# A change to a kernel

A Trainium2 kernel in raw Bass for eight cores. Each change is traced through the code before it is run; then its result is given, and at the end why.

## The inputs

From the reference program:

~~~python
D_MODEL = 1024
BATCH = 8
SEQ = 2048
DEPTH = 2
CHUNK = 64
Q_BLOCK = 128
N_A = DEPTH // 2
N_B = DEPTH - N_A
CONV_W = 3
N_HEADS = 8
QK_NOPE = 128
QK_ROPE = 64
V_HEAD = 128
Q_LORA = 384
KV_LORA = 256
D_FF = 2816
ROPE_THETA = 10000.0
EPS = 1e-6
NEG_INF = -1e30
MAX_POS_OFFSET = 8192
kernel_name = 'yoco_shortconv_mla_convffn'
def setup_inputs(seed: int = 0) -> dict:
    key = jax.random.key(seed)
    ks = jax.random.split(key, 32)
    f32 = jnp.float32
    resid = (2 * DEPTH) ** -0.5
    def w(k, shape, fan_in, extra=1.0):
        return jax.random.normal(k, shape, f32) * (fan_in ** -0.5) * extra
    def gain(k, shape):
        return 1.0 + 0.02 * jax.random.normal(k, shape, f32)
    x = jax.random.normal(ks[0], (BATCH, SEQ, D_MODEL), f32)
    offsets = jax.random.randint(ks[1], (BATCH, 1), 0, MAX_POS_OFFSET, dtype=jnp.int32)
    positions = offsets + jnp.arange(SEQ, dtype=jnp.int32)[None, :]
    return {
        'x': x,
        'positions': positions,
        'attn_norm': gain(ks[2], (DEPTH, D_MODEL)),
        'ffn_norm': gain(ks[3], (DEPTH, D_MODEL)),
        'final_norm': gain(ks[4], (D_MODEL,)),
        'sc_w_in': w(ks[5], (N_A, D_MODEL, 3 * D_MODEL), D_MODEL),
        'sc_conv_w': w(ks[6], (N_A, CONV_W, D_MODEL), CONV_W),
        'sc_w_out': w(ks[7], (N_A, D_MODEL, D_MODEL), D_MODEL, resid),
        'kv_in_norm': gain(ks[8], (D_MODEL,)),
        'w_dkv': w(ks[9], (D_MODEL, KV_LORA), D_MODEL),
        'kv_latent_norm': gain(ks[10], (KV_LORA,)),
        'w_kr': w(ks[11], (D_MODEL, QK_ROPE), D_MODEL),
        'w_uk': w(ks[12], (KV_LORA, N_HEADS * QK_NOPE), KV_LORA),
        'w_uv': w(ks[13], (KV_LORA, N_HEADS * V_HEAD), KV_LORA),
        'w_dq': w(ks[14], (N_B, D_MODEL, Q_LORA), D_MODEL),
        'q_latent_norm': gain(ks[15], (N_B, Q_LORA)),
        'w_uq': w(ks[16], (N_B, Q_LORA, N_HEADS * (QK_NOPE + QK_ROPE)), Q_LORA),
        'w_o': w(ks[17], (N_B, N_HEADS * V_HEAD, D_MODEL), N_HEADS * V_HEAD, resid),
        'ffn_w_up': w(ks[18], (DEPTH, D_MODEL, 2 * D_FF), D_MODEL),
        'ffn_conv_w': w(ks[19], (DEPTH, CONV_W, D_FF), CONV_W),
        'ffn_conv_b': 0.02 * jax.random.normal(ks[20], (DEPTH, D_FF), f32),
        'ffn_w_down': w(ks[21], (DEPTH, D_FF, D_MODEL), D_FF, resid),
    }
~~~

## The kernel

This version passes the check below. Parts that the changes do not touch are left out, as marked.

~~~python
import contextlib
import math
import numpy as np
import concourse.bass as bass
import concourse.mybir as mybir
from concourse.bass_utils import run_bass_kernel_spmd
F32 = mybir.dt.float32
BF16 = mybir.dt.bfloat16
I32 = mybir.dt.int32
ALU = mybir.AluOpType
AF = mybir.ActivationFunctionType
S = 2048
D = 1024
NTT = 4
TT = 512
DFF = 2816
NHC = 22
GRP = 4
NHEAD = 8
EPS = 1e-6
SCALE = 192.0 ** -0.5
TWO_PI = 2.0 * math.pi
PI_LIM = 3.1415925
K = 1024
VW = 130
HSLOT = 12 * K + 16 * VW * 2
C_ATTN = 0
C_FFN = 16
C_FINAL = 32
C_KVIN = 40
C_KVLAT = 48
C_QLAT = 50
C_SCW = 56
C_FCW = 80
C_FCB = 212
C_INVF = 256
C_SIGN = 257
C_BIAS = 258
C_NCOL = 264
GROUPS = [(g0, min(g0 + GRP, NHC)) for g0 in range(0, NHC, GRP)]
LASTG = len(GROUPS) - 1
class Signal:
    def __init__(self, sem, known):
        self.sem = sem
        self.known = known
        self.value = 0
        self.after = {}
    def up(self, event, by=1):
        self.value += by
        assert event not in self.after, event
        self.after[event] = self.value
        return self.sem, by
    def at(self, event):
        return self.sem, (0 if self.known is None else self.known[event])
class Engine:
    def __init__(self, q):
        self.q = q
        self.seen = {}
    def wait_ge(self, sem, value):
        if value > self.seen.get(sem.name, 0):
            self.q.wait_ge(sem, value)
            self.seen[sem.name] = value
class Banks:
    def __init__(self):
        self.bank = {}
        self.before = {}
        self.holder = {}
        self.rings = {}
    def ring(self, name, ids):
        self.rings[name] = [list(ids), 0]
    def resize(self, name, n):
        ids, i = self.rings[name]
        b = ids[(i - 1) % len(ids)] if i else -1
        self.rings[name] = [list(range(n)), (b + 1) % n if b < n else 0]
    def take(self, name, product):
        r = self.rings[name]
        b = r[0][r[1] % len(r[0])]
        r[1] += 1
        self.bank[product] = b
        self.before[product] = self.holder.get(b)
        self.holder[b] = product
def closing(nm, n):
    out = [[] for _ in range(n)]
    out[0] = [("sq", nm, 6, 2), ("sqm", nm, 4, 2)]
    out[1] = [("sqm", nm, 6, 2)]
    out[2] = [("fin", nm)]
    for c in range(8):
        out[3 + c * (n - 3) // 8].append(("sc", nm, c))
    return out
def plan():
    steps = []
    bk = Banks()
    for name, ids in (("mb", range(6)), ("nb", (6, 7)), ("s", (0, 1, 2)), ("o", (3, 4, 5)), ("m7", (6, 7))):
        bk.ring(name, ids)
    ring = {"main": "mb"}
    def put(*some):
        for st in some:
            kind = st[0]
            if kind == "sqm":
                if st[2] == 0:
                    bk.take("mb" if st[1][0] in ("lq", "lk") else "nb", ("norm", st[1]))
            elif kind in ("unit", "oc", "up", "down", "lat", "kr", "krj"):
                bk.take("mb", st)
            elif kind in ("qx", "qn", "kn", "qp", "vh", "turn"):
                bk.take(ring["main"], st)
            elif kind == "score":
                bk.take("s", st)
            elif kind == "pv" and st[3] == 0:
                bk.take("o", ("o",) + st[1:3] + (0,))
                bk.take("o", ("o",) + st[1:3] + (1,))
            steps.append(st)
    def fill(lists, i):
        if i < len(lists):
            put(*lists[i])
    def squares(nm):
        return [("sq", nm, c, 2) for c in (0, 2, 4, 6)]
    def sums(nm):
        return [("sqm", nm, c, 2) for c in (0, 2, 4, 6)]
    def scales(nm):
        return [("sc", nm, c) for c in range(8)]
    def opened(nm):
        return [[("sq", nm, 6, 2), ("sqm", nm, 4, 2)], [("sqm", nm, 6, 2)], [("fin", nm)] + scales(nm)]
    def out_tiles(which, tt, nm, beside=()):
        for oc in range(8):
            put(("oc", which, oc, tt))
            fill(beside, oc)
            if oc in (3, 5, 7):
                put(("sq", nm, oc - 3, 2))
            if oc in (5, 7):
                put(("sqm", nm, oc - 5, 2))
    def unit(j, tt, beside=()):
        for gi in range(3):
            put(("unit", j, tt, gi))
            fill(beside, gi)
        put(("conv", j, tt))
    def beside_units(nm):
        q, m, sc = squares(nm), sums(nm), scales(nm)
        if nm == ("n0", 1):
            return [[], [[], q[0:2], q[2:4] + m[0:2]], [m[2:4], [("fin", nm)], sc[0:3]], [sc[3:6], sc[6:8]]]
        return [[q[0:1], q[1:2] + m[0:1], q[2:3] + m[1:2]], [q[3:4] + m[2:3], m[3:4], [("fin", nm)]],
                [sc[0:3], sc[3:6], sc[6:8]], []]
# ... lines 142 to 144 left out
    for tt in range(3):
# ... lines 146 to 154 left out
        for tt in range(NTT):
# ... lines 156 to 159 left out
    def proj_stage(which, n):
        for tt in range(NTT):
            out_tiles(which, tt, (n, tt), closing((n, tt - 1), 8) if tt else ())
    def ffn(l, first, opening):
        fillers = []
        lag = []
        def up(j, tt, downs=()):
            put(("up", l, j, tt, 0))
            if opening:
                put(*opening.pop(0))
            put(("up", l, j, tt, 1))
            if opening:
                put(*opening.pop(0))
            put(("taps", l, j, tt))
            while lag:
                put(lag.pop(0))
            gate = ("gate", l, j, tt)
            if downs:
                put(*downs)
                put(gate)
            else:
                lag.append(gate)
            for _ in range(2):
                if fillers:
                    put(fillers.pop(0))
        put(("dn", l, 0), ("dn", l, 1))
        for gi in range(LASTG + 1):
            g0, g1 = GROUPS[gi]
            if l == 0 and gi in (0, 1, 2):
                put(("stage", gi))
            if l == 0 and gi == 3:
                fillers.extend(("rot", tt, i) for tt in range(NTT) for i in range(9))
            todo = [("down", l, gi - 1, tt, oc) for tt in range(NTT) for oc in range(8)] if 0 < gi < LASTG else []
            per = len(todo) // ((g1 - g0) * NTT)
            for j in range(g0, g1):
                for tt in range(NTT):
                    ds, todo = todo[:per], todo[per:]
                    if (j, tt) == (0, 0):
                        put(("edge", l))
                        up(0, 0)
                    else:
                        up(j, tt, ds)
                    if (j, tt) == (0, 1):
                        bk.resize("mb", 8)
                if j + 3 < NHC:
                    put(("wup", l, j + 3))
            if 0 < gi < LASTG:
                put(("dn", l, gi + 1))
        put(*fillers)
        put(*lag)
        bk.resize("mb", 6)
    put(*[("wup", 0, j) for j in range(3)])
    proj_stage("w_out", "n1")
    ffn(0, True, opened(("n1", 3)))
    def kvq(tt, beside):
        for i, c in enumerate((2, 3, 4, 0, 1)):
            put(("lat", tt, c))
            fill(beside, i)
        put(("kr", tt), ("table", tt))
        fill(beside, 5)
        q, k = ("lq", tt), ("lk", tt)
        return [[("sq", q, 0, 2)], [("sq", q, 2, 1), ("sqm", q, 0, 2), ("krj", tt)],
                [("sq", k, 0, 2), ("sqm", q, 2, 1)], [("fin", q), ("sqm", k, 0, 2)],
                [("fin", k), ("sc", q, 0), ("sc", q, 1)], [("sc", q, 2), ("sc", k, 0), ("sc", k, 1)]]
    put(("sin",), ("wa", "uk"))
    out_tiles("down0", 0, ("n2", 0))
    out_tiles("down0", 1, ("n2", 1), closing(("n2", 0), 8))
    out_tiles("down0", 2, ("n2", 2), closing(("n2", 1), 8))
    lat = kvq(0, closing(("n2", 2), 6))
    out_tiles("down0", 3, ("n2", 3), lat)
    put(("wa", "uq", 0), ("wa", "qr", 0), ("wa", "uv"), ("wa", "uq", 1), ("wa", "qr", 1))
    lat = kvq(1, closing(("n2", 3), 6))
    lat = kvq(2, lat)
    lat = kvq(3, lat)
    def head_pieces(hd):
        pair, out = (hd + 1) // 2, []
        for tt in range(NTT):
            some = [(kind, hd, tt) for kind in ("qn", "kn", "vh")]
            if hd == 0:
                some = [("qx", 0, tt)] + some[:2] + [("qp", 0, tt)] + some[2:]
            elif pair < NHEAD // 2 and tt // 2 == (hd + 1) % 2:
                some = [("qx", pair, tt)] + some[:2] + [("qp", pair, tt)] + some[2:]
            out += some
        if hd + 2 < NHEAD:
            out.append(("wa", "uq", hd + 2))
        if hd in (0, 2):
            out.append(("wa", "qr", hd // 2 + 2))
        return out
    put(("blank", 0))
    for i, p in enumerate(head_pieces(0)):
        put(p)
        fill(lat, i)
    put(("blank", 1))
    blocks = [(hd, qt, kb) for hd in range(NHEAD) for qt in range(NTT) for kb in range(4 * qt + 4)]
    ring["main"] = "m7"
    look = 2
    pieces, turns = [], []
    for j in range(look):
        put(("score",) + blocks[j])
    for i, (hd, qt, kb) in enumerate(blocks):
        if qt == 0 and kb == 0:
            put(*pieces)
            pieces = head_pieces(hd + 1) if hd + 1 < NHEAD else []
            start, n_pieces = i, len(pieces)
            if hd == NHEAD - 1:
                put(*[("wo", oc) for oc in range(8)])
                put(*[("wup", 1, j) for j in range(3)])
        if i + look < len(blocks):
            if blocks[i + look][0] != hd:
                put(*pieces)
                pieces = []
            put(("score",) + blocks[i + look])
        if pieces and (i - start) * n_pieces >= (n_pieces - len(pieces)) * 37:
            put(pieces.pop(0))
        put(("pv", hd, qt, kb))
        if turns and i >= turns[0][0]:
            put(turns.pop(0)[1])
        if kb == 4 * qt + 1:
            put(("even", hd, qt, 0))
        elif kb == 4 * qt + 3:
            put(("even", hd, qt, 1))
            turns.append((i + 2, ("turn", hd, qt)))
    put(*[st for _, st in turns])
    proj_stage("w_o", "n3")
    ffn(1, False, opened(("n3", 3)))
    for tt in range(NTT):
        out_tiles("down1", tt, ("n4", tt), closing(("n4", tt - 1), 8) if tt else ())
        if tt:
            put(("store", tt - 1))
    for some in opened(("n4", 3)):
        put(*some)
    put(("last store",))
    return steps, bk
def build_once(known):
    nc = bass.Bass("TRN2", target_bir_lowering=False)
    steps, bk = plan()
    def dram(name, shape, dt, kind="ExternalInput"):
        return nc.dram_tensor(name, shape, dt, kind=kind).ap()
    xT_d = dram("xT", [NTT, 128, 8 * TT], F32)
    pos_d = dram("pos", [128, S], I32)
    cst_d = dram("cst", [128, C_NCOL], F32)
# ... lines 301 to 312 left out
    wo_d = dram("w_o", [8, 128, 8 * 128], F32)
    out_d = dram("outT", [NTT, 128, 8 * TT], F32, kind="ExternalOutput")
    with contextlib.ExitStack() as stack:
        class Mem:
            def __init__(self, name, nbytes):
                h = stack.enter_context(nc.sbuf_tensor("sb_" + name, [128, nbytes // 2], BF16))
                self.view = {BF16: h[:, :], F32: h[:, :].bitcast(F32), I32: h[:, :].bitcast(I32)}
            def at(self, off, n, dt=BF16, p0=0, p1=128):
                sz = 2 if dt == BF16 else 4
                return self.view[dt][p0:p1, off // sz: off // sz + n]
        hbuf = Mem("h", 64 * K)
        A = Mem("A", 32 * K)
        B = Mem("B", 2 * HSLOT + 2 * VW)
# ... lines 326 to 330 left out
        E = Mem("E", 18 * K)
# ... lines 332 to 336 left out
        banks = [stack.enter_context(nc.psum_tensor("ps%d" % i, [128, TT], F32)) for i in range(8)]
        def signal(name):
            sig = Signal(stack.enter_context(nc.semaphore(name)), None if known is None else known[name])
            signals[name] = sig
            return sig
        signals = {}
        pe_done = signal("pe_done")
        act_done = signal("act_done")
        dve_done = signal("dve_done")
        pool_done = signal("pool_done")
        cst_in, cb_in, pos_in = signal("cst_in"), signal("cb_in"), signal("pos_in")
        x_in = [signal("x0_in_%d" % i) for i in range(4)] + [signal("x%d_in" % t) for t in range(1, NTT)]
        win_in = [signal("win_in_%d" % i) for i in range(4)]
        wout_in = signal("wout_in")
        wup_in = [signal("wup_in_%d" % i) for i in range(3)]
        dn_in = [signal("wdown_in_%d" % i) for i in range(2)]
        kvst_in = [signal("stage_in_%d" % i) for i in range(3)]
        wuk_in, wuv_in = signal("wuk_in"), signal("wuv_in")
        wuq_in = [signal("wuq_in_%d" % i) for i in range(2)]
        wqr_in = [signal("wqr_in_%d" % i) for i in range(2)]
        sin_moved = [signal("sin_moved_%d" % t) for t in range(NTT)]
        cos_moved = [signal("cos_moved_%d" % t) for t in range(NTT)]
        kr_moved = signal("kr_moved")
        wo_in = [signal("wo_in_%d" % i) for i in range(8)]
        out_done = signal("out_done")
        def ccol(i):
            return cst.at(4 * i, 1, F32)
        ccol_eps = ccol(C_NCOL - 1)
        ones = cb.at(0, 128)
        Jm = cb.at(256, 128)
        ident = cb.at(512, 128)
        swap = cb.at(768, 128)
        def bank(product, lo=0, hi=TT, p0=0, p1=128):
            return banks[bk.bank[product]][p0:p1, lo:hi]
        def H(c, tt, n=1):
            return hbuf.at((tt * 8 + c) * 2 * K, n * TT, F32)
        def As(c, tt):
            return A.at((tt * 8 + c) * K, TT)
        def Bs(r, tt):
            return B.at((r * 4 + tt) * K, TT)
        def win_slot(j):
            i = (0, 1, 2, 3, 0, 1, 0, 1)[j]
            return i, (W2.at(0, 3072), W2.at(6 * K, 3072), W3.at(0, 3072), W3.at(6 * K, 3072))[i]
        def panel(oc):
            return W4.at(oc * 2 * K, 1024)
        def up_slot(j):
            return W3.at((j % 3) * 4 * K, 2048)
        def dn_slot(gi):
            g0, g1 = GROUPS[gi]
            return W4.at((gi % 2) * 8 * K, (g1 - g0) * 1024).rearrange("p (j n) -> p j n", j=g1 - g0)
        def ab(j, tt):
            return Bs(((j // GRP) % 2) * 4 + j % GRP, tt)
        def T0(tt):
            return W2.at(tt * 2 * K, TT, F32)
# ... lines 391 to 398 left out
        def wuq_slot(hd):
            return W4.at(4 * K + (hd % 2) * 768, 384).rearrange("p (k n) -> p k n", k=3)
        def wqr_slot(pair):
            return W4.at(4 * K + 1536 + (pair % 2) * 768, 384).rearrange("p (k n) -> p k n", k=3)
        def sines(tt):
            return A.at((tt * 8 + 6) * K, TT, F32)
        def qcos(tt):
            return E.at((10 + 2 * (tt % 2)) * K, TT, F32)
        def qsin(tt):
            return E.at((16 + tt % 2) * K, TT)
        def qrope(pair, lo, n):
            return B.at((pair % 2) * HSLOT + 8 * K + 32 * VW + 2 * lo, n)
        def krope(hd, lo, n):
            return W1.at(2 * lo, n) if hd % 2 else W2.at(8 * K + 2 * lo, n)
        def ckv(c, tt):
            return Dg.at((c * 4 + tt) * K, TT)
        def cq(c, tt):
            return W3.at((c * 4 + tt) * K, TT)
        def kr(tt, p1=128):
            return W2.at(8 * K + tt * K, TT, BF16, 0, p1)
        def raw(tt, c, n=1):
            return (E.at(c * 2 * K, n * TT, F32), B.at(HSLOT + 2 * c * K, n * TT, F32))[tt % 2]
        def HB(hd, r, lo, n, p0=0, p1=128):
            return B.at((hd % 2) * HSLOT + r * 4 * K + 2 * lo, n, BF16, p0, p1)
        def values(hd):
            return B.at((hd % 2) * HSLOT + 8 * K, 16 * VW).rearrange("p (b n) -> p b n", b=16)
        def values_first(hd):
            at = (hd % 2) * HSLOT // 2 + 4 * K
            v = B.view[BF16]
            return bass.AP(v.tensor, v.offset + at, [list(v.ap[0]), [HSLOT - at, 2], [1, 129]])
        def flat_out(hd, qt, qb=0, n=4):
            return E.at(8 * K + ((hd * NTT + qt) % 2) * K + qb * 256, n * 128)
        def pt(i):
            return E.at(i * K, TT)
        def nsrc(nm, c, n=1):
            st, tt = nm
            return raw(tt, 2 + c, n) if st == "lq" else raw(tt, c, n) if st == "lk" else H(c, tt, n)
        def ndst(nm, c):
            st, tt = nm
            return cq(c, tt) if st == "lq" else ckv(c, tt) if st == "lk" else H(c, tt) if st == "n4" else As(c, tt)
        def ninv(nm):
            return {"lq": B.at(HSLOT + 11 * K, TT, F32), "lk": B.at(HSLOT + 13 * K, TT, F32)}.get(nm[0], rsb.at(0, TT, F32))
        N_CHUNKS = {"lq": 3, "lk": 2}
        N_FEAT = {"lq": 384.0, "lk": 256.0}
        N_GAIN = {"n0": C_ATTN, "n1": C_FFN, "n2": None, "n3": C_FFN + 8, "n4": C_FINAL, "lq": C_QLAT, "lk": C_KVLAT}
        sq_no = {}
        for st in steps:
            if st[0] == "sq":
                sq_no[st] = len(sq_no)
        sq_of = {i: st for st, i in sq_no.items()}
        def sq_slot(st):
            return sq.at((sq_no[st] % 2) * 2 * K, st[3] * TT)
        def drained(product):
            on_act = act_done.known is not None and ("read", product) in act_done.known
            return (act_done if on_act else dve_done).at(("read", product))
        exp_no = {}
        for st in steps:
            if st[0] == "pv":
                exp_no[st] = len(exp_no)
        p_slot, p_before, p_last, n_full = {}, {}, {}, 0
        for st in exp_no:
            d = st[3] - 4 * st[2]
            p_slot[st] = n_full % 3 if d < 0 else 3 + d
            n_full += d < 0
            p_before[st] = p_last.get(p_slot[st])
            p_last[p_slot[st]] = st
        def tensor(q):
            pe = Engine(q)
            def bank_free(product):
                if bk.before[product] is not None:
                    pe.wait_ge(*drained(bk.before[product]))
            for st in steps:
                kind = st[0]
                if kind == "sqm":
                    _, nm, c0, n = st
                    product = ("norm", nm)
                    if c0 == 0:
                        pe.wait_ge(*cb_in.at("cb"))
                        bank_free(product)
                    pe.wait_ge(*act_done.at(("sq",) + st[1:]))
                    for i in range(n):
                        ins = q.matmul(bank(product), ones, sq_slot(("sq",) + st[1:])[:, i * TT:(i + 1) * TT],
                                       start=(c0 + i == 0), stop=(c0 + i == N_CHUNKS.get(nm[0], 8) - 1))
                    ins.then_inc(*pe_done.up(st))
                elif kind == "unit":
# ... lines 484 to 486 left out
                    pe.wait_ge(*win_in[slot].at(j))
                    bank_free(st)
                    for k in range(8):
                        pe.wait_ge(*dve_done.at(("sc", ("n0", tt), k)))
                        ins = q.matmul(bank(st), wv[:, k, (1, 2, 0)[gi], :], As(k, tt), start=(k == 0), stop=(k == 7))
                    ins.then_inc(*pe_done.up(st))
                elif kind == "oc" and st[1] in ("w_out", "w_o"):
                    _, which, oc, tt = st
                    wv = panel(oc).rearrange("p (k n) -> p k n", k=8)
                    if which == "w_out":
                        pe.wait_ge(*wout_in.at("w_out"))
                    else:
                        pe.wait_ge(*wo_in[oc].at("w_o"))
                    bank_free(st)
                    for k in range(8):
                        if which == "w_out":
                            src = Bs(k, tt)
                            pe.wait_ge(*dve_done.at(("z", k, tt)))
                        else:
                            src = As(k, tt)
                            pe.wait_ge(*dve_done.at(("read", ("turn", k, tt))))
                        ins = q.matmul(bank(st), wv[:, k, :], src, start=(k == 0), stop=(k == 7))
                    ins.then_inc(*pe_done.up(st))
                elif kind == "up":
                    _, l, j, tt, half = st
                    wv = up_slot(j).rearrange("p (k t n) -> p k t n", k=8, t=2)
                    pe.wait_ge(*wup_in[j % 3].at((l, j)))
                    bank_free(st)
                    for k in range(8):
                        pe.wait_ge(*dve_done.at(("sc", (("n1", "n3")[l], tt), k)))
                        ins = q.matmul(bank(st), wv[:, k, half, :], As(k, tt), start=(k == 0), stop=(k == 7))
                    ins.then_inc(*pe_done.up(st))
                elif kind == "down" or kind == "oc":
# ... lines 520 to 522 left out
                    else:
                        _, which, oc, tt = st
                        l = int(which[-1])
                        gis = (LASTG - 1, LASTG)
                    bank_free(st)
                    todo = [(gi, j) for gi in gis for j in range(*GROUPS[gi])]
                    for gi, j in todo:
# ... lines 530 to 533 left out
                    ins.then_inc(*pe_done.up(st))
                elif kind in ("lat", "kr"):
                    tt = st[1]
                    bank_free(st)
                    pe.wait_ge(*pool_done.at(("fold", "kr" if kind == "kr" else "dq" if st[2] >= 2 else "dkv", 7)))
                    for k in range(8):
# ... lines 540 to 543 left out
                        else:
                            w = wdkv[:, k, st[2] * 128:(st[2] + 1) * 128]
                        pe.wait_ge(*dve_done.at(("sc", ("n2", tt), k)))
                        ins = q.matmul(bank(st), w, As(k, tt), start=(k == 0), stop=(k == 7))
                    ins.then_inc(*pe_done.up(st))
                elif kind == "krj":
                    bank_free(st)
                    pe.wait_ge(*dve_done.at(("read", ("kr", st[1]))))
                    q.matmul(bank(st), Jm, RTk, start=True, stop=True).then_inc(*pe_done.up(st))
                elif kind == "qp":
                    bank_free(st)
                    pe.wait_ge(*dve_done.at(("read", ("qx",) + st[1:])))
                    q.matmul(bank(st), swap, qsin(st[2]), start=True, stop=True).then_inc(*pe_done.up(st))
                elif kind in ("qx", "qn"):
                    _, which, tt = st
# ... lines 559 to 565 left out
                    for k in range(3):
                        pe.wait_ge(*dve_done.at(("sc", ("lq", tt), k)))
                        ins = q.matmul(bank(st), wq[:, k, :], cq(k, tt), start=(k == 0), stop=(k == 2))
                    ins.then_inc(*pe_done.up(st))
                elif kind == "kn":
# ... lines 571 to 573 left out
                    for k in range(2):
                        pe.wait_ge(*dve_done.at(("sc", ("lk", tt), k)))
                        ins = q.matmul(bank(st), wukv[:, k, hd * 128:(hd + 1) * 128], ckv(k, tt),
                                       start=(k == 0), stop=(k == 1))
                    ins.then_inc(*pe_done.up(st))
                elif kind == "vh":
                    _, hd, tt = st
                    pe.wait_ge(*wuv_in.at("w_uv"))
                    pe.wait_ge(*dve_done.at(("sc", ("lk", tt), 1)))
                    bank_free(st)
                    for b4 in range(4):
# ... lines 585 to 588 left out
                elif kind == "score":
                    _, hd, qt, kb = st
                    c0 = max(0, 128 * (kb - 4 * qt))
                    pe.wait_ge(*dve_done.at(("read", ("kn", hd, kb // 4))))
                    if hd == 0:
                        pe.wait_ge(*dve_done.at(("read", ("krj", kb // 4))))
                    elif hd == 1:
                        pe.wait_ge(*pool_done.at("zero odd kr"))
                        pe.wait_ge(*kr_moved.at("kr"))
                    pe.wait_ge(*dve_done.at(("read", ("qn", hd, qt))))
                    pe.wait_ge(*dve_done.at(("read", ("qp", hd // 2, qt))))
                    bank_free(st)
                    q.matmul(bank(st, c0), HB(hd, 1, kb * 128, 128), HB(hd, 0, qt * TT + c0, TT - c0),
                             start=True, stop=False)
                    q.matmul(bank(st, c0), krope(hd, kb * 128, 128), qrope(hd // 2, qt * TT + c0, TT - c0),
                             start=False, stop=True).then_inc(*pe_done.up(st))
                elif kind == "pv":
                    _, hd, qt, kb = st
                    c0 = max(0, 128 * (kb - 4 * qt))
                    pe.wait_ge(*dve_done.at(("read", ("vh", hd, kb // 4))))
                    pe.wait_ge(*act_done.at(st))
                    for qb in range(c0 // 128, 4):
                        o = ("o", hd, qt, qb // 2)
                        if kb == 0 and qb % 2 == 0:
                            bank_free(o)
                        lo = (qb % 2) * 129
                        p = pt(p_slot[st])[:, qb * 128:(qb + 1) * 128]
                        if kb == 0 and qb % 2 == 0:
                            ins = q.matmul(bank(o, 0, 258), p, values_first(hd), start=True, stop=False)
                        else:
                            ins = q.matmul(bank(o, lo, lo + 129), p, values(hd)[:, kb, 0:129], start=False,
                                           stop=(qb % 2 == 1 and kb == 4 * qt + qb))
                    ins.then_inc(*pe_done.up(st))
                elif kind == "turn":
                    _, hd, qt = st
                    bank_free(st)
                    for qb in range(4):
                        pe.wait_ge(*dve_done.at(("read", ("o", hd, qt, qb // 2))))
                        ins = q.matmul(bank(st, qb * 128, (qb + 1) * 128), flat_out(hd, qt, qb, 1), ident,
                                       start=True, stop=True)
                    ins.then_inc(*pe_done.up(st))
        def scalar(q):
            act = Engine(q)
            for st in steps:
                kind = st[0]
                if kind == "sq":
                    _, nm, c0, n = st
                    if sq_no[st] >= 2:
                        act.wait_ge(*pe_done.at(("sqm",) + sq_of[sq_no[st] - 2][1:]))
                    for c in range(c0, c0 + n):
                        if nm[0] == "n0":
                            act.wait_ge(*(x_in[c // 2].at("x") if nm[1] == 0 else x_in[3 + nm[1]].at("x")))
                        elif nm[0] == "lq":
                            act.wait_ge(*act_done.at(("read", ("lat", nm[1], 2 + c))))
                        elif nm[0] == "lk":
                            act.wait_ge(*act_done.at(("read", ("lat", nm[1], c))))
                        else:
                            which = {"n1": "w_out", "n2": "down0", "n3": "w_o", "n4": "down1"}[nm[0]]
                            act.wait_ge(*dve_done.at(("read", ("oc", which, c, nm[1]))))
                    q.activation(out=sq_slot(st), in_=nsrc(nm, c0, n), func=AF.Square).then_inc(*act_done.up(st))
                elif kind == "fin":
                    nm = st[1]
                    last = [s_ for s_ in sq_no if s_[1] == nm][-1]
                    before = fin_before.get(st)
                    act.wait_ge(*pe_done.at(("sqm",) + last[1:]))
                    act.wait_ge(*dve_done.at("eps"))
                    if before is not None:
                        act.wait_ge(*dve_done.at(("sc", before, N_CHUNKS.get(before[0], 8) - 1)))
                    q.activation(out=ninv(nm), in_=bank(("norm", nm)), func=AF.Ln, bias=ccol_eps,
                                 scale=1.0 / N_FEAT.get(nm[0], float(D))).then_inc(*act_done.up(("read", ("norm", nm))))
                    act.wait_ge(*act_done.at(("read", ("norm", nm))))
                    q.activation(out=ninv(nm), in_=ninv(nm), func=AF.Exp, scale=-0.5).then_inc(*act_done.up(st))
# ... lines 661 to 685 left out
                elif kind == "lat":
                    _, tt, c = st
                    if tt >= 2:
                        act.wait_ge(*dve_done.at(("sc", ("lq", tt - 2), c - 2) if c >= 2 else ("sc", ("lk", tt - 2), c)))
                    act.wait_ge(*pe_done.at(st))
                    q.copy(out=raw(st[1], st[2]), in_=bank(st)).then_inc(*act_done.up(("read", st)))
# ... lines 692 to 710 left out
        for st in steps:
# ... lines 712 to 716 left out
        for st in steps:
# ... lines 718 to 724 left out
        def vector(q):
# ... lines 726 to 729 left out
            def add_to_h(product, oc, tt):
                dve.wait_ge(*pe_done.at(product))
                if ("h", oc, tt) in dve_done.after:
                    dve.wait_ge(dve_done.sem, dve_done.after[("h", oc, tt)])
                q.tensor_tensor(out=H(oc, tt), in0=bank(product), in1=H(oc, tt), op=ALU.add).then_inc(
                    *dve_done.up(("read", product)))
                dve_done.after[("h", oc, tt)] = dve_done.value
            def evict(product, dst, p1=128):
                dve.wait_ge(*pe_done.at(product))
                q.tensor_copy(out=dst, in_=bank(product, 0, TT, 0, p1)).then_inc(*dve_done.up(("read", product)))
            for st in steps:
# ... lines 741 to 815 left out
                elif kind == "rot":
# ... lines 817 to 830 left out
                    elif i == 1:
                        ins = q.tensor_scalar(out=turns, in0=a, scalar1=1.0 / TWO_PI, scalar2=None, op0=ALU.mult)
                    elif i == 2:
                        ins = q.tensor_copy(out=b, in_=turns)
                    elif i in (3, 4):
                        ins = q.scalar_tensor_tensor(out=a, in0=b, scalar=-(c1 if i == 3 else TWO_PI - c1), in1=a,
# ... lines 837 to 845 left out
                                                     op0=ALU.mult, op1=ALU.min)
                    ins.then_inc(*dve_done.up(st))
                elif kind == "sin":
                    q.memset(W2.at(8 * K, S, BF16, 64, 128), 0.0).then_inc(*dve_done.up("zero kr"))
                elif kind == "kr":
                    dve.wait_ge(*pe_done.at(st))
                    dve.wait_ge(*act_done.at(("sin", st[1])))
                    q.tensor_tensor(out=RTk, in0=bank(st), in1=T0(st[1]), op=ALU.mult).then_inc(
                        *dve_done.up(("read", st)))
                elif kind == "krj":
                    evict(st, kr(st[1], 64), 64)
                elif kind == "blank":
                    q.memset(values(st[1])[:, :, 128:129], 1.0).then_inc(*dve_done.up(st + ("ones",)))
                    if st[1] == 0:
                        q.memset(B.at(2 * HSLOT, VW), 0.0).then_inc(*dve_done.up("zero block"))
                        dve.wait_ge(*dve_done.at(("sc", ("lk", 2), 1)))
                        for d in range(4):
                            q.memset(E.at((3 + d) * K + 256 * d, 64, BF16, 64, 128), 0.0).then_inc(
                                *dve_done.up(("zero p", d)))
                elif kind == "qx":
                    _, pair, tt = st
                    if pair or tt >= 2:
                        dve.wait_ge(*dve_done.at(("read", ("qp", pair, tt - 2) if tt >= 2 else ("qp", pair - 1, tt + 2))))
                    dve.wait_ge(*pe_done.at(st))
                    dve.wait_ge(*cos_moved[tt].at("cos"))
                    q.tensor_tensor(out=qcos(tt), in0=bank(st), in1=T0(tt), op=ALU.mult).then_inc(
                        *dve_done.up(("cos part", pair, tt)))
                    q.tensor_tensor(out=qsin(tt), in0=bank(st), in1=sines(tt), op=ALU.mult).then_inc(
                        *dve_done.up(("read", st)))
                elif kind == "qn":
                    evict(st, HB(st[1], 0, st[2] * TT, TT))
                elif kind == "kn":
                    evict(st, HB(st[1], 1, st[2] * TT, TT))
                elif kind == "qp":
                    _, pair, tt = st
                    dve.wait_ge(*pe_done.at(st))
                    dve.wait_ge(*dve_done.at(("cos part", pair, tt)))
                    q.tensor_tensor(out=qrope(pair, tt * TT, TT), in0=bank(st), in1=qcos(tt), op=ALU.add).then_inc(
                        *dve_done.up(("read", st)))
                elif kind == "vh":
                    dve.wait_ge(*pe_done.at(st))
                    q.tensor_copy(out=values(st[1])[:, 4 * st[2]:4 * st[2] + 4, 0:128],
                                  in_=bank(st).rearrange("p (b n) -> p b n", b=4)).then_inc(*dve_done.up(("read", st)))
                elif kind == "even":
                    _, hd, qt, half = st
                    o = ("o", hd, qt, half)
                    n = hd * NTT + qt
                    inv = hal.at(((2 * n + half) % 4) * 8, 2, F32)
                    if n >= 2:
                        dve.wait_ge(*pe_done.at(("turn", (n - 2) // NTT, (n - 2) % NTT)))
                    dve.wait_ge(*pe_done.at(("pv", hd, qt, 4 * qt + 2 * half + 1)))
                    q.reciprocal(out=inv, in_=bank(o, 128, 258)[:, ::129]).then_inc(*dve_done.up(("inv", hd, qt, half)))
                    dve.wait_ge(*dve_done.at(("inv", hd, qt, half)))
                    for i in range(2):
                        ins = q.tensor_scalar(out=flat_out(hd, qt, 2 * half + i, 1),
                                              in0=bank(o, i * 129, i * 129 + 128), scalar1=inv[:, i:i + 1],
                                              scalar2=None, op0=ALU.mult)
                    ins.then_inc(*dve_done.up(("read", o)))
                elif kind == "turn":
                    if st[1] >= 6:
                        dve.wait_ge(*dve_done.at(("read", ("qx", 3, 3))))
                    evict(st, As(*st[1:]))
        def gpsimd(q):
            pool = Engine(q)
            def fold(name, dst, off, ncol, gcol):
                for k in range(8):
                    q.tensor_scalar(out=dst[:, k, :], in0=W2.at(off + k * ncol * 4, ncol, F32), scalar1=ccol(gcol + k),
                                    scalar2=None, op0=ALU.mult).then_inc(*pool_done.up(("fold", name, k)))
            def load_win(j):
                slot, w = win_slot(j)
                q.dma_start(out=w, in_=win_d[j], max_dma_last_dim=4096).then_inc(*win_in[slot].up(j, 16))
            q.dma_start(out=cb.at(0, 512), in_=cb_d[:, :], max_dma_last_dim=4096).then_inc(*cb_in.up("cb", 16))
            pool.wait_ge(*x_in[1].at("x"))
            load_win(0)
# ... lines 920 to 928 left out
            for st in steps:
# ... lines 930 to 934 left out
                elif kind == "wup":
# ... lines 936 to 940 left out
                    else:
                        pool.wait_ge(*pe_done.at(("qn", NHEAD - 1, 3)))
                    q.dma_start(out=up_slot(j), in_=wup_d[l, j], max_dma_last_dim=4096).then_inc(
                        *wup_in[j % 3].up((l, j), 16))
# ... lines 945 to 962 left out
                elif kind == "wa":
# ... lines 964 to 969 left out
                    else:
# ... lines 971 to 973 left out
                        else:
                            pool.wait_ge(*pe_done.at(("qn" if st[1] == "uq" else "qx", n - 2, 3)))
                        if st[1] == "uq":
                            q.dma_start(out=wuq_slot(n), in_=wuq_d[n].rearrange("p (k n) -> p k n", k=3),
# ... lines 978 to 981 left out
                elif kind == "krj" and st[1] == 3:
                    pool.wait_ge(*pe_done.at(("lat", 3, 1)))
                    q.memset(W1.at(0, S, BF16, 0, 64), 0.0).then_inc(*pool_done.up("zero odd kr"))
                elif kind == "wo":
                    oc = st[1]
                    pool.wait_ge(*pe_done.at(("vh", NHEAD - 1, 3)))
                    q.dma_start(out=panel(oc), in_=wo_d[oc], max_dma_last_dim=4096).then_inc(*wo_in[oc].up("w_o", 16))
        def sync(q):
# ... lines 990 to 993 left out
            for tt, slot in ((1, 0), (2, 2), (3, 3)):
                sp.wait_ge(*win_in[slot].at(slot))
                q.dma_start(out=H(0, tt, 8), in_=xT_d[tt]).then_inc(*x_in[3 + tt].up("x", 16))
            for st in steps:
                kind = st[0]
                if kind == "stage" and st[1] == 0:
                    sp.wait_ge(*pe_done.at(("unit", 7, 3, 2)))
                    q.dma_start(out=W2.at(0, 2048, F32), in_=wdkv_d[:, :]).then_inc(*kvst_in[0].up("w", 16))
                    q.dma_start(out=W2.at(8 * K, 1024, F32), in_=wkr_d[:, :]).then_inc(*kvst_in[1].up("w", 16))
                elif kind == "stage" and st[1] == 1:
                    sp.wait_ge(*pool_done.at(("fold", "kr", 7)))
                    q.dma_start(out=W2.at(0, 3072, F32), in_=wdq_d[:, :]).then_inc(*kvst_in[2].up("w", 16))
                elif kind == "rot" and st[2] == 0:
                    tt = st[1]
                    if tt:
                        sp.wait_ge(*dve_done.at(("rot", tt - 1, 6)))
                    q.dma_start(out=E.at(8 * K, TT, I32), in_=pos_d[:, tt * TT:(tt + 1) * TT]).then_inc(
                        *pos_in.up(tt, 16))
                elif kind == "table":
                    tt = st[1]
                    sp.wait_ge(*dve_done.at(("read", ("kr", tt))))
                    for lo, of in ((0, 96), (32, 64), (64, 96), (96, 64)):
                        q.dma_start(out=sines(tt)[lo:lo + 32, :], in_=T0(tt)[of:of + 32, :]).then_inc(
                            *sin_moved[tt].up(lo, 16))
                    sp.wait_ge(*sin_moved[tt].at(96))
                    q.dma_start(out=T0(tt)[64:128, :], in_=T0(tt)[0:64, :]).then_inc(*cos_moved[tt].up("cos", 16))
                elif kind == "krj" and st[1] == 3:
                    sp.wait_ge(*pe_done.at(("lat", 3, 1)))
                    sp.wait_ge(*dve_done.at(("read", st)))
                    q.dma_start(out=W1.at(0, S, BF16, 64, 128), in_=W2.at(8 * K, S, BF16, 0, 64)).then_inc(
                        *kr_moved.up("kr", 16))
                elif kind == "store":
                    tt = st[1]
                    sp.wait_ge(*dve_done.at(("sc", ("n4", tt), 7)))
                    q.dma_start(out=out_d[tt], in_=H(0, tt, 8)).then_inc(*out_done.up(tt, 16))
                elif kind == "last store":
                    for c in (1, 3, 5, 7):
                        sp.wait_ge(*dve_done.at(("sc", ("n4", 3), c)))
                        q.dma_start(out=out_d[3, :, (c - 1) * TT:(c + 1) * TT], in_=H(c - 1, 3, 2)).then_inc(
                            *out_done.up((3, c), 16))
                    sp.wait_ge(*out_done.at((3, 7)))
        with nc.Block() as block:
            block.tensor(tensor)
            block.scalar(scalar)
# ... lines 1038 to 1041 left out
def build():
    _, known = build_once(None)
    nc, again = build_once(known)
    assert again == known
    return nc
def _kchunk(w):
    K, N = w.shape
    return np.ascontiguousarray(w.reshape(K // 128, 128, N).transpose(1, 0, 2))
# ... lines 1050 to 1053 left out
    def put(col, vec):
        n = vec.shape[0] // 128
        cst[:, col:col + n] = vec.reshape(n, 128).T
# ... lines 1057 to 1069 left out
    half = 32
# ... lines 1071 to 1087 left out
    def panels(w):
        t = _kchunk(w).reshape(128, 8, 8, 128).transpose(2, 0, 1, 3)
        return np.ascontiguousarray(t).reshape(8, 128, 8 * 128)
# ... lines 1091 to 1108 left out
def _prep_core(inp, b):
    x = inp["x"][b]
    xT = np.ascontiguousarray(x.T.reshape(8, 128, NTT, TT).transpose(2, 1, 0, 3)).reshape(NTT, 128, 8 * TT)
    pos = np.ascontiguousarray(np.broadcast_to(inp["positions"][b].astype(np.int32)[None, :], (128, S)))
    return {"xT": xT, "pos": pos}
_NC_CACHE = []
# ... lines 1115 to 1131 left out
def kernel(**inputs):
    out, _ = run(inputs)
    return out
~~~

## The check

Each version is built for the chip and then run in the instruction-level simulator with its race detector on. The run must end, and the outputs must be finite and agree with the reference within bounds. A version can fail by a data race, a semaphore race, a deadlock, NaN or inf, wrong values, a read of memory that it has not written, or a refusal by the build. The simulator fills memory that was never written with NaN and refuses most reads of bytes that still belong to an earlier tile. The race detector takes semaphore waits and drains, with what follows from them, as order. Queue order serves between TensorE's matmuls and transposes, except in the row-tile case below; on another engine it does not order a compute instruction's write after an earlier compute instruction's read, whatever the distance. It also counts as data races, when nothing orders them, two engines on one PSUM bank and 32-partition quadrant, reads included; two matmuls from different row tiles of one tiling mode into one bank and quadrant; and two Pool instructions in which different Q7 cores both read or both write the same 16 partitions, the cores being counted from each operand's start partition. A wait on an engine's compute instruction covers its earlier compute instructions. Most reads of SBUF or PSUM bytes last written under another tensor's name are refused, padding included.

## Change 1, to the kernel above

~~~diff
--- before.py
+++ after.py
@@ -101,7 +101,7 @@
                     bk.take("mb" if st[1][0] in ("lq", "lk") else "nb", ("norm", st[1]))
             elif kind in ("unit", "oc", "up", "down", "lat", "kr", "krj"):
                 bk.take("mb", st)
-            elif kind in ("qx", "qn", "kn", "qp", "vh", "turn"):
+            elif kind in ("qx", "qn", "kn", "qp", "vh"):
                 bk.take(ring["main"], st)
             elif kind == "score":
                 bk.take("s", st)
@@ -235,9 +235,7 @@
         pair, out = (hd + 1) // 2, []
         for tt in range(NTT):
             some = [(kind, hd, tt) for kind in ("qn", "kn", "vh")]
-            if hd == 0:
-                some = [("qx", 0, tt)] + some[:2] + [("qp", 0, tt)] + some[2:]
-            elif pair < NHEAD // 2 and tt // 2 == (hd + 1) % 2:
+            if pair < NHEAD // 2 and tt // 2 == (hd + 1) % 2:
                 some = [("qx", pair, tt)] + some[:2] + [("qp", pair, tt)] + some[2:]
             out += some
         if hd + 2 < NHEAD:
@@ -245,22 +243,30 @@
         if hd in (0, 2):
             out.append(("wa", "qr", hd // 2 + 2))
         return out
+    def first_pieces(tt):
+        return [(kind, 0, tt) for kind in ("qx", "qn", "kn", "qp", "vh")]
     put(("blank", 0))
-    for i, p in enumerate(head_pieces(0)):
+    for i, p in enumerate(first_pieces(0)):
         put(p)
         fill(lat, i)
+    put(*lat[5])
     put(("blank", 1))
+    first = {}
+    for tt, slots in ((1, (0, 0, 1, 1, 4)), (2, (6, 7, 13, 8, 15)), (3, (17, 18, 25, 20, 27))):
+        for i, p in zip(slots, first_pieces(tt)):
+            first.setdefault(i, []).append(p)
+    first[28] = [("wa", "uq", 2), ("wa", "qr", 2)]
     blocks = [(hd, qt, kb) for hd in range(NHEAD) for qt in range(NTT) for kb in range(4 * qt + 4)]
     ring["main"] = "m7"
     look = 2
-    pieces, turns = [], []
+    pieces = []
     for j in range(look):
         put(("score",) + blocks[j])
     for i, (hd, qt, kb) in enumerate(blocks):
         if qt == 0 and kb == 0:
             put(*pieces)
             pieces = head_pieces(hd + 1) if hd + 1 < NHEAD else []
-            start, n_pieces = i, len(pieces)
+            start, n_pieces = i if hd else 9, len(pieces)
             if hd == NHEAD - 1:
                 put(*[("wo", oc) for oc in range(8)])
                 put(*[("wup", 1, j) for j in range(3)])
@@ -269,17 +275,16 @@
                 put(*pieces)
                 pieces = []
             put(("score",) + blocks[i + look])
-        if pieces and (i - start) * n_pieces >= (n_pieces - len(pieces)) * 37:
+        if hd == 0:
+            put(*first.get(i, ()))
+        if pieces and (i - start) * n_pieces >= (n_pieces - len(pieces)) * (37 if hd else 28):
             put(pieces.pop(0))
         put(("pv", hd, qt, kb))
-        if turns and i >= turns[0][0]:
-            put(turns.pop(0)[1])
         if kb == 4 * qt + 1:
             put(("even", hd, qt, 0))
         elif kb == 4 * qt + 3:
             put(("even", hd, qt, 1))
-            turns.append((i + 2, ("turn", hd, qt)))
-    put(*[st for _, st in turns])
+            put(("turn", hd, qt))
     proj_stage("w_o", "n3")
     ffn(1, False, opened(("n3", 3)))
     for tt in range(NTT):
@@ -358,6 +363,7 @@
         cos_moved = [signal("cos_moved_%d" % t) for t in range(NTT)]
         kr_moved = signal("kr_moved")
         wo_in = [signal("wo_in_%d" % i) for i in range(8)]
+        turned = [signal("turned_%d" % i) for i in range(NTT)]
         out_done = signal("out_done")
         def ccol(i):
             return cst.at(4 * i, 1, F32)
@@ -427,7 +433,7 @@
             v = B.view[BF16]
             return bass.AP(v.tensor, v.offset + at, [list(v.ap[0]), [HSLOT - at, 2], [1, 129]])
         def flat_out(hd, qt, qb=0, n=4):
-            return E.at(8 * K + ((hd * NTT + qt) % 2) * K + qb * 256, n * 128)
+            return E.at((8, 9, 14, 15)[qt] * K + qb * 256, n * 128)
         def pt(i):
             return E.at(i * K, TT)
         def nsrc(nm, c, n=1):
@@ -504,7 +510,7 @@
                             pe.wait_ge(*dve_done.at(("z", k, tt)))
                         else:
                             src = As(k, tt)
-                            pe.wait_ge(*dve_done.at(("read", ("turn", k, tt))))
+                            pe.wait_ge(*turned[tt].at((k, tt)))
                         ins = q.matmul(bank(st), wv[:, k, :], src, start=(k == 0), stop=(k == 7))
                     ins.then_inc(*pe_done.up(st))
                 elif kind == "up":
@@ -618,14 +624,6 @@
                         else:
                             ins = q.matmul(bank(o, lo, lo + 129), p, values(hd)[:, kb, 0:129], start=False,
                                            stop=(qb % 2 == 1 and kb == 4 * qt + qb))
-                    ins.then_inc(*pe_done.up(st))
-                elif kind == "turn":
-                    _, hd, qt = st
-                    bank_free(st)
-                    for qb in range(4):
-                        pe.wait_ge(*dve_done.at(("read", ("o", hd, qt, qb // 2))))
-                        ins = q.matmul(bank(st, qb * 128, (qb + 1) * 128), flat_out(hd, qt, qb, 1), ident,
-                                       start=True, stop=True)
                     ins.then_inc(*pe_done.up(st))
         def scalar(q):
             act = Engine(q)
@@ -855,6 +853,8 @@
                 elif kind == "krj":
                     evict(st, kr(st[1], 64), 64)
                 elif kind == "blank":
+                    if st[1]:
+                        dve.wait_ge(*dve_done.at(("sc", ("lk", 3), 1)))
                     q.memset(values(st[1])[:, :, 128:129], 1.0).then_inc(*dve_done.up(st + ("ones",)))
                     if st[1] == 0:
                         q.memset(B.at(2 * HSLOT, VW), 0.0).then_inc(*dve_done.up("zero block"))
@@ -891,8 +891,8 @@
                     o = ("o", hd, qt, half)
                     n = hd * NTT + qt
                     inv = hal.at(((2 * n + half) % 4) * 8, 2, F32)
-                    if n >= 2:
-                        dve.wait_ge(*pe_done.at(("turn", (n - 2) // NTT, (n - 2) % NTT)))
+                    if hd:
+                        dve.wait_ge(*turned[qt].at((hd - 1, qt)))
                     dve.wait_ge(*pe_done.at(("pv", hd, qt, 4 * qt + 2 * half + 1)))
                     q.reciprocal(out=inv, in_=bank(o, 128, 258)[:, ::129]).then_inc(*dve_done.up(("inv", hd, qt, half)))
                     dve.wait_ge(*dve_done.at(("inv", hd, qt, half)))
@@ -901,10 +901,6 @@
                                               in0=bank(o, i * 129, i * 129 + 128), scalar1=inv[:, i:i + 1],
                                               scalar2=None, op0=ALU.mult)
                     ins.then_inc(*dve_done.up(("read", o)))
-                elif kind == "turn":
-                    if st[1] >= 6:
-                        dve.wait_ge(*dve_done.at(("read", ("qx", 3, 3))))
-                    evict(st, As(*st[1:]))
         def gpsimd(q):
             pool = Engine(q)
             def fold(name, dst, off, ncol, gcol):
@@ -1022,6 +1018,14 @@
                     sp.wait_ge(*dve_done.at(("read", st)))
                     q.dma_start(out=W1.at(0, S, BF16, 64, 128), in_=W2.at(8 * K, S, BF16, 0, 64)).then_inc(
                         *kr_moved.up("kr", 16))
+                elif kind == "turn":
+                    _, hd, qt = st
+                    for half in range(2):
+                        sp.wait_ge(*dve_done.at(("read", ("o", hd, qt, half))))
+                    if hd >= 6:
+                        sp.wait_ge(*dve_done.at(("read", ("qx", 3, 3))))
+                    q.dma_start_transpose(out=As(hd, qt).rearrange("p (b n) -> p b n", b=4),
+                                          in_=flat_out(hd, qt)).then_inc(*turned[qt].up((hd, qt), 16))
                 elif kind == "store":
                     tt = st[1]
                     sp.wait_ge(*dve_done.at(("sc", ("n4", tt), 7)))
~~~

### Trace

1. Hunks in order.
   - `plan.put`: "turn" no longer takes a bank from ring m7 (banks 6, 7).
   - `head_pieces`: the hd 0 case is gone; other heads keep their condition.
   - New `first_pieces`: tt 0 is put before attention, `put(*lat[5])` and `("blank", 1)` follow, and tt 1, 2, 3 go to block indices through `first`. `first[28]` holds two weight loads.
   - Pacing for hd 0: `start` = 9, divisor 28 instead of 37.
   - "turn" is put straight after `("even", hd, qt, 1)`.
   - New semaphores `turned[0..3]`.
   - `flat_out` moves to E at 8, 9, 14, 15 K, by qt.
   - The w_o matmuls wait on `turned`; the PE "turn" branch goes.
   - DVE: "blank" 1 waits on `("sc", ("lk", 3), 1)`; "even" waits on `turned[qt]`; the "turn" evict goes.
   - SP: a `dma_start_transpose` from E to As, incrementing `turned[qt]` by 16.

2. `lat` from `kvq(3, ...)` has six lists. The loop over `first_pieces(0)` has five trips and fills lists 0 to 4; `put(*lat[5])` puts the sixth, `sc q 2, sc k 0, sc k 1`. Do qn and kn of tt 3 still follow their sc steps? They are put at i = 18 and 25, well after. This closes.

3. Blank 1 writes column 128 of `values(1)`, B at HSLOT+8K to about HSLOT+12.06K. That overlaps raw(3, 4) at HSLOT+8K..10K and the lq inverse at HSLOT+11K..13K. The new wait names `("sc", ("lk", 3), 1)`, the last DVE read of tt 3, put just before in `lat[5]`; a wait covers earlier DVE instructions, and those follow the ScalarE squares through fin and sqm. No race here, and the wait names an earlier step.

4. Score and pv needs of head 0. Blocks: qt 0 is i = 0..3, qt 1 is 4..11, qt 2 is 12..23, qt 3 is 24..39. Scores are put two trips ahead.
   - score(0,1,0) at i = 2 needs qn and qp of tt 1, put at 0 and 1. score(0,1,4) at i = 6 needs kn(0,1), put at 1. pv at 8 needs vh at 4.
   - score(0,2,0) at i = 10 needs qn 7 and qp 8. score(0,2,8) at 18 needs kn 13; pv at 20 needs vh 15.
   - score(0,3,0) at 22 needs qn 18 and qp 20. score(0,3,12) at 34 needs kn 25; pv at 36 needs vh 27.
   Every producer precedes its consumer.

5. E layout: `pt` slots 0 to 6 fill 0..7K. `flat_out` takes 8..10K and 14..16K; `qcos` 10..14K; `qsin` 16..18K. These are disjoint. Old raw data of tt 2 reached 10K, but "blank" 0 on DVE waited for `("sc", ("lk", 2), 1)` before any "even".

6. The rope scratch: `qcos(tt)` and `qsin(tt)` have two slots, by tt % 2. DVE at "qx" waits `("read", ("qp", pair, tt - 2) if tt >= 2 else ("qp", pair - 1, tt + 2))`. Is the qp named always earlier in DVE's own program?
   - Head 0: qx(0,2) at i = 6 names qp(0,0), put before attention. qx(0,3) at 17 names qp(0,1), put at 1. Both earlier.
   - Head 1: `head_pieces(1)` has pair = 1 and adds qx and qp where `tt // 2 == (hd + 1) % 2` = 0, so for tt 0 and 1. The list is qx(1,0), qn(1,0), kn(1,0), qp(1,0), vh(1,0), qx(1,1), qn(1,1), kn, qp, vh, then three each for tt 2 and 3, then `("wa", "uq", 3)`: n_pieces = 17.

7. Running the pacing test for hd 0, `(i - 9) * 17 >= put_so_far * 28`:
   - i = 0..8: negative against 0, nothing.
   - i = 9: 0 >= 0, qx(1,0). It names qp(0,2), put at 8. Earlier, so satisfied.
   - i = 10: 17 against 28, no. i = 11: 34 >= 28, qn(1,0). i = 12: 51 against 56, no. i = 13: 68 >= 56, kn(1,0). i = 14: 85 >= 84, qp(1,0). i = 15: 102 against 112, no. i = 16: 119 >= 112, vh(1,0). i = 17: 136 against 140, no.
   - i = 18: 153 >= 140, piece 5, qx(1,1).
   qx(1,1) has pair 1 and tt 1, so it names `("qp", 0, 3)`.

8. Where is qp(0,3)? `zip((17, 18, 25, 20, 27), first_pieces(3))` pairs qx 17, qn 18, kn 25, qp 20, vh 27. So qp(0,3) is put at i = 20, two trips after qx(1,1). In the DVE stream, built by `for st in steps`, the wait of qx(1,1) stands before the instruction that does `dve_done.up(("read", ("qp", 0, 3)))`. Could another engine raise `dve_done`? Only DVE instructions carry its `up`. The second build takes `known[event]`, the later count, and `Engine.wait_ge` skips only values already seen; this value lies ahead of every value DVE has reached. DVE therefore waits on its own later instruction.

9. Did the old schedule have this order? There all of head 0, qp(0,3) included, was put before the block loop, so qx(1,1) came after it. The new order moves qp(0,3) past qx(1,1). The wait is not superfluous either: qx(0,3) at i = 17 writes `qcos(3)` at E 12K, and qx(1,1) writes the same slot before qp(0,3) has read it.

10. First build pass: `Signal.at` returns value 0 when `known` is None, so the first pass completes; `again == known` holds as both passes number events alike. Nothing in these lines reorders the steps.

11. The transpose itself. Source `flat_out` is bf16 [128, 512], destination As(hd, qt) viewed [128, 4, 128] in SBUF, issued from SP. The Trainium skill's DMA page allows transposing from the hardware-generated queues, with 2-byte data, into SBUF, partitions a multiple of 16 and 32-byte alignment. All offsets are multiples of 1K, and only SP issues transposes, so there is one stream. Block qb lands at columns qb*128, which is what w_o reads. The skill does not give the builder's shape rule for this call.

12. Order around the transpose: SP waits for both halves of `("read", ("o", hd, qt, half))`. Rewriting `flat_out` for the next head waits `turned[qt].at((hd - 1, qt))`, 16 per head, before the reciprocal; the next DMA on that semaphore follows that DVE work, so increments are ordered. For hd >= 6, overwriting `sines` waits on qx(3,3). w_o reads As(k, tt) after 16*(k+1). No fault.

13. The `inv` columns: four slots, reused after two qt. The removed wait on the PE turn also guarded them. pv of index 2n+4 waits through `bank_free` on o of index 2n+1 (ring of three banks), and the reciprocal waits on that pv, so the earlier scalar reads are covered.

14. Weighing: the transpose, the new E slots and the semaphores hold on the printed lines. The DVE wait in step 8 is a self-wait in program order, independent of timing, so it is met on every schedule; DVE stops at qx(1,1), PE then runs out of drained banks, and SP and the rest stall. The forecast is a deadlock in head 0 of attention. What is left uncertain is mainly whether the builder refuses the transpose call first.

Verdict before the run: it deadlocks (chance of passing: 3 in 100).

### Result

The version deadlocked.

~~~text
DeadlockException: Deadlock detected!
simulate(): machine quiescent with 5 timeline(s) still parked — deadlock:
  Core 0: DVE waits for an instruction of its own.
  Core 0: DVE is stuck at I-13439 (EventSemaphore, just before kernel.py:871): dve_done (Sem102) is 965 and must be >= 969. DVE I-13441 (TensorTensor, kernel.py:871) would add 1, but comes 2 instructions after this wait, on the same engine; 845 more instructions would add to it.
  Core 0: PL is stuck at I-15272 (EventSemaphore, just before kernel.py:973): pe_done (Sem100) is 619 and must be >= 651. PE I-4218 (Matmult, kernel.py:562) would add 1, but comes 1 instruction after I-4217, where PE is stuck; 1100 more instructions would add to it.
  Core 0: PE is stuck at I-4217 (EventSemaphore, just before kernel.py:562): dve_done (Sem102) is 965 and must be >= 967. DVE I-13441 (TensorTensor, kernel.py:871) would add 1, but comes 2 instructions after I-13439, where DVE is stuck; 845 more instructions would add to it.
  Core 0: SP is stuck at I-15406 (EventSemaphore, just before kernel.py:1027): dve_done (Sem102) is 965 and must be >= 972. DVE I-13441 (TensorTensor, kernel.py:871) would add 1, but comes 2 instructions after I-13439, where DVE is stuck; 845 more instructions would add to it.
  Core 0: ACT is stuck at I-10262 (EventSemaphore, just before kernel.py:704): pe_done (Sem100) is 619 and must be >= 622. PE I-4218 (Matmult, kernel.py:562) would add 1, but comes 1 instruction after I-4217, where PE is stuck; 1100 more instructions would add to it.
~~~

## Trying a fix

Step 8 of the trace found it. DVE holds 965 and needs 969: qx(1,1) would add 966 and 967, qn(1,1) 968, and qp(0,3) 969. PE's 967 is qx(1,1)'s read, awaited for the bank of qp(0,3). A repair can put qp(0,3) before qx(1,1) and keep the wait.

~~~diff
--- before.py
+++ after.py
@@ -253,5 +253,5 @@
     put(("blank", 1))
     first = {}
-    for tt, slots in ((1, (0, 0, 1, 1, 4)), (2, (6, 7, 13, 8, 15)), (3, (17, 18, 25, 20, 27))):
+    for tt, slots in ((1, (0, 0, 1, 1, 4)), (2, (6, 7, 13, 8, 15)), (3, (17, 18, 25, 18, 27))):
         for i, p in zip(slots, first_pieces(tt)):
             first.setdefault(i, []).append(p)
~~~

At i = 18 the `first` pieces are put before the paced piece, so the order becomes qn(0,3), qp(0,3), qx(1,1). The wait then names an earlier DVE instruction, and qp(0,3) takes the bank of qx(0,3), drained earlier. qx(1,0) at 9 already follows qp(0,2) at 8. No space or count changes. The remaining risk is a fault later in the run, above all the element order or order rules of `dma_start_transpose`, which the deadlock hid. Chance of passing: 85 in 100.

The patched version passed the check.

The run confirms the order qp(0,3), then qx(1,1), and that no later fault stops the check; the patched version was not run on a chip. The patch cures the fault: the wait stays and now names an earlier DVE instruction. It keeps the whole change and gives up only the two blocks between qn(0,3) and qp(0,3). The pacing of head 1, `i if hd else 9` and divisor 28, could have been mended instead.

## Why change 1 failed

The deciding rule, from the code and the message: one engine's stream cannot pass a wait on a later instruction of its own. In the passing kernel all of head 0 precedes the block loop, which kept every such wait behind its event. The Trainium skill's TensorE page calls VectorE's queue strict FIFO, so a chip would hang too; not run.

The trace in hindsight. The forecast was right. Steps 6 to 8 decided it, and their pacing and slots hold when recounted. The result settles that the builder accepts the transpose call, the doubt left by steps 11 and 14. The patched version keeps that call and the new `flat_out` offsets, and its pass shows that the layout and order argued in steps 5, 12 and 13 hold in the check. Step 11's claim that only SP issues transposes partly rested on left-out lines.

To carry over. When a change interleaves one head's pieces with another's, compute the slot of each piece and check that every wait on the same engine's own event names a piece put earlier in that engine's stream.
